# A change to a kernel

A Trainium2 kernel in raw Bass for eight cores. Each change is traced through the code before it is run; then its result is given, and at the end why.

## The inputs

From the reference program:

~~~python
D_MODEL = 1024
BATCH = 32
SEQ = 2048
DEPTH = 1
DEC_BATCH = 8
DEC_SEQ = 2048
PAST_LEN = 128
MLA_HEADS = 8
QK_NOPE = 128
QK_ROPE = 64
QK_HEAD = QK_NOPE + QK_ROPE
V_HEAD = 128
Q_LORA = 256
KV_LORA = 256
ROPE_THETA = 10000.0
Q_BLOCK = 128
CONV_DIM = 512
CONV_WIDTH = 31
D_FF = 4 * D_MODEL
EPS = 1e-6
IN_COLS = Q_LORA + KV_LORA + QK_ROPE + 2 * CONV_DIM + 2 * D_MODEL
SPLITS = [Q_LORA, Q_LORA + KV_LORA, Q_LORA + KV_LORA + QK_ROPE, Q_LORA + KV_LORA + QK_ROPE + 2 * CONV_DIM]
kernel_name = "gated_mla_conformer_encoder"
def setup_inputs(seed: int = 0) -> dict:
    key = jax.random.key(seed)
    ks = jax.random.split(key, 20)
    def w(k, shape, fan_in):
        return jax.random.normal(k, shape, jnp.float32) * (fan_in ** -0.5)
    def gain(k, shape):
        return 1.0 + 0.05 * jax.random.normal(k, shape, jnp.float32)
    def bias(k, shape):
        return 0.01 * jax.random.normal(k, shape, jnp.float32)
    L = DEPTH
    return {
        "x_prompt": jax.random.normal(ks[0], (BATCH, SEQ, D_MODEL), jnp.float32),
        "x_sample": jax.random.normal(ks[1], (DEC_BATCH, DEC_SEQ, D_MODEL), jnp.float32),
        "g_mix": gain(ks[2], (L, D_MODEL)),
        "w_in": w(ks[3], (L, D_MODEL, IN_COLS), D_MODEL),
        "g_q_lat": gain(ks[4], (L, Q_LORA)),
        "w_uq": w(ks[5], (L, Q_LORA, MLA_HEADS * QK_HEAD), Q_LORA),
        "g_kv_lat": gain(ks[6], (L, KV_LORA)),
        "w_ukv": w(ks[7], (L, KV_LORA, MLA_HEADS * (QK_NOPE + V_HEAD)), KV_LORA),
        "g_qk_q": gain(ks[8], (L, QK_HEAD)),
        "g_qk_k": gain(ks[9], (L, QK_HEAD)),
        "w_o_attn": w(ks[10], (L, MLA_HEADS * V_HEAD, D_MODEL), MLA_HEADS * V_HEAD),
        "w_dw": w(ks[11], (L, CONV_WIDTH, 1, CONV_DIM), CONV_WIDTH),
        "b_dw": bias(ks[12], (L, CONV_DIM)),
        "g_conv_ln": gain(ks[13], (L, CONV_DIM)),
        "b_conv_ln": bias(ks[14], (L, CONV_DIM)),
        "w_o_conv": w(ks[15], (L, CONV_DIM, D_MODEL), CONV_DIM),
        "w_out": w(ks[16], (L, D_MODEL, D_MODEL), D_MODEL),
        "g_ffn": gain(ks[17], (L, D_MODEL)),
        "w_ff1": w(ks[18], (L, D_MODEL, D_FF), D_MODEL),
        "w_ff2": w(ks[19], (L, D_FF, D_MODEL), D_FF),
    }
~~~

## The kernel

This version passes the check below. Parts that the changes do not touch are left out, as marked.

~~~python
import numpy as np
from contextlib import ExitStack
import concourse.bass as bass
import concourse.mybir as mybir
from concourse.bass_utils import run_bass_kernel_spmd
F32 = mybir.dt.float32
BF16 = mybir.dt.bfloat16
AF = mybir.ActivationFunctionType
ALU = mybir.AluOpType
D = 1024
H = 8
QKH = 192
QL = 256
KVL = 256
CD = 512
CW = 31
DFF = 4096
EPS = 1e-6
INC = 3648
QB = 512
NCORES = 8
RING = 3
RECIP_ACT = True
QUAD = None
def _dsize(dt):
    return mybir.dt.size(dt)
class Op:
    __slots__ = ("eng", "fn", "waits", "sig", "sigval", "dma_key", "dma_val")
class Sched:
    ENGS = ("pe", "act", "dve", "pool", "sp")
    def __init__(self, nc, es, tag):
        self.nc = nc
        self.es = es
        self.tag = tag
        self.streams = {e: [] for e in self.ENGS}
        self.recs = {}
        self.dma_cnt = {}
        self.nops = 0
# ... lines 39 to 57 left out
    def _scan(self, reg, is_write, deps, eng=None):
        name, lo, hi, p0, p1 = reg
        rr = name == "psum"
        for r in self.recs.get(name, ()):
            if r[0] < hi and lo < r[1] and r[2] < p1 and p0 < r[3]:
                if is_write or r[5] or (rr and r[4].eng != eng):
                    kind = "raw" if (r[5] and not is_write) else "other"
                    prev = deps.get(r[4])
                    if prev is None or kind == "raw":
                        deps[r[4]] = kind
    def _record(self, reg, op, is_write):
        name, lo, hi, p0, p1 = reg
        lst = self.recs.setdefault(name, [])
        if is_write:
            lst[:] = [r for r in lst if not (lo <= r[0] and r[1] <= hi and p0 <= r[2] and r[3] <= p1)]
        else:
            lst[:] = [r for r in lst if not (not r[5] and r[4].eng == op.eng and r[4].dma_key is None
                                             and op.dma_key is None
                                             and r[0] == lo and r[1] == hi and r[2] == p0 and r[3] == p1)]
        lst.append((lo, hi, p0, p1, op, is_write))
    def add(self, eng, fn, reads=(), writes=(), dma_key=None):
        op = Op()
        op.eng = eng
        op.fn = fn
        op.sig = False
        op.sigval = 0
        op.dma_key = dma_key
        op.dma_val = 0
        rregs = [g for g in (self.region(a) for a in reads) if g is not None]
        wregs = [g for g in (self.region(a) for a in writes) if g is not None]
        deps = {}
        for g in rregs:
            self._scan(g, False, deps, eng)
        for g in wregs:
            self._scan(g, True, deps, eng)
        waits = []
        for p, kind in deps.items():
            if p.dma_key is not None:
                waits.append(("dma", p.dma_key, 16 * self.dma_cnt[p.dma_key]))
            else:
                if p.eng == eng and eng == "pe":
                    continue
                p.sig = True
                waits.append(("eng", p))
        op.waits = waits
        for g in rregs:
            self._record(g, op, False)
        for g in wregs:
            self._record(g, op, True)
        if dma_key is not None:
            self.dma_cnt[dma_key] = self.dma_cnt.get(dma_key, 0) + 1
            op.dma_val = 16 * self.dma_cnt[dma_key]
        self.streams[eng].append(op)
        self.nops += 1
        return op
    def mm(self, out, lhsT, rhs, start, stop):
        self.add("pe", lambda e: e.matmul(out, lhsT=lhsT, rhs=rhs, start=start, stop=stop),
                 reads=[lhsT, rhs], writes=[out])
    def tr(self, out, in_, ident):
        self.add("pe", lambda e: e.transpose(out=out, in_=in_, identity=ident),
                 reads=[in_, ident], writes=[out])
    def act(self, out, in_, func, scale=1.0, bias=0.0, accum=None):
        reads = [in_]
        if not isinstance(scale, (int, float)):
            reads.append(scale)
        if not isinstance(bias, (int, float)):
            reads.append(bias)
        writes = [out] + ([accum] if accum is not None else [])
        kw = {}
        if accum is not None:
            kw["accum_out"] = accum
        self.add("act", lambda e: e.activation(out=out, in_=in_, func=func, scale=scale, bias=bias, **kw),
                 reads=reads, writes=writes)
    def rsqrt_act(self, out, in_, scale, eps):
        self.act(out, in_, AF.Ln, scale=scale, bias=eps)
        self.act(out, out, AF.Exp, scale=-0.5)
    def ts(self, eng, out, in0, s1, op0, s2=None, op1=None):
        reads = [in0]
        if not isinstance(s1, (int, float)):
            reads.append(s1)
        if s2 is not None and not isinstance(s2, (int, float)):
            reads.append(s2)
        kw = {}
        if op1 is not None:
            kw["op1"] = op1
        self.add(eng, lambda e: e.tensor_scalar(out=out, in0=in0, scalar1=s1, scalar2=s2, op0=op0, **kw),
                 reads=reads, writes=[out])
    def tt(self, eng, out, in0, in1, op):
        self.add(eng, lambda e: e.tensor_tensor(out=out, in0=in0, in1=in1, op=op),
                 reads=[in0, in1], writes=[out])
    def stt(self, out, in0, scalar, in1, op0, op1):
        reads = [in0, in1]
        if not isinstance(scalar, (int, float)):
            reads.append(scalar)
        self.add("dve", lambda e: e.scalar_tensor_tensor(out=out, in0=in0, scalar=scalar, in1=in1, op0=op0, op1=op1),
                 reads=reads, writes=[out])
    def copy(self, eng, out, in_):
        if eng == "act":
            self.add("act", lambda e: e.activation(out=out, in_=in_, func=AF.Copy), reads=[in_], writes=[out])
        else:
            self.add(eng, lambda e: e.tensor_copy(out=out, in_=in_), reads=[in_], writes=[out])
    def recip(self, out, in_, on_dve=False):
        if RECIP_ACT and not on_dve:
            self.act(out, in_, AF.Ln)
            self.act(out, out, AF.Exp, scale=-1.0)
        else:
            self.add("dve", lambda e: e.reciprocal(out=out, in_=in_), reads=[in_], writes=[out])
    def memset(self, eng, out, val):
        self.add(eng, lambda e: e.memset(out, val), writes=[out])
    def dma(self, out, in_, key, reads=(), writes=(), slow=False):
        kw = {"allow_slow_non_contiguous": True} if slow else {}
        self.add("sp", lambda e: e.dma_start(out=out, in_=in_, **kw), reads=reads, writes=writes, dma_key=key)
    def final_wait(self):
        op = Op()
        op.eng = "sp"
        op.fn = None
        op.sig = False
        op.sigval = 0
        op.dma_key = None
        op.dma_val = 0
        op.waits = [("dma", k, 16 * c) for k, c in self.dma_cnt.items()]
        self.streams["sp"].append(op)
    def emit(self):
        nc = self.nc
        es = self.es
        esem = {e: es.enter_context(nc.semaphore(f"{self.tag}_e_{e}")) for e in self.ENGS if e != "sp"}
        dsem = {}
        for i, k in enumerate(self.dma_cnt):
            dsem[k] = es.enter_context(nc.semaphore(f"{self.tag}_d{i}"))
        for e, ops in self.streams.items():
            n = 0
            for op in ops:
                if op.dma_key is None and op.sig:
                    n += 1
                    op.sigval = n
        def run(ename, eng):
            waited = {}
            for op in self.streams[ename]:
                for w in op.waits:
                    if w[0] == "dma":
                        sem, val, sid = dsem[w[1]], w[2], ("d", w[1])
                    else:
                        p = w[1]
                        sem, val, sid = esem[p.eng], p.sigval, ("e", p.eng)
                    if val > waited.get(sid, 0):
                        eng.wait_ge(sem, val)
                        waited[sid] = val
                if op.fn is None:
                    continue
                inst = op.fn(eng)
                if op.dma_key is not None:
                    inst.then_inc(dsem[op.dma_key], 16)
                elif op.sig:
                    inst.then_inc(esem[ename], 1)
        with nc.Block() as block:
            @block.tensor
            def _(e):
                run("pe", e)
            @block.scalar
            def _(e):
                run("act", e)
            @block.vector
            def _(e):
                run("dve", e)
            @block.gpsimd
            def _(e):
                run("pool", e)
            @block.sync
            def _(e):
                run("sp", e)
class BufPool:
    def __init__(self, items):
        self.free = list(items)
    def get(self):
        assert self.free, "buffer pool exhausted (emission-order bug)"
        return self.free.pop(0)
    def put(self, x):
        self.free.append(x)
    def take(self, x):
        for i, f in enumerate(self.free):
            if f is x:
                return self.free.pop(i)
        raise AssertionError("requested buffer not free (emission-order bug)")
class WStream:
    def __init__(self, sch, ring, units):
        self.sch = sch
        self.ring = ring
        self.units = units
        self.R = ring.shape[1]
        self.freeslots = list(range(self.R))
        self.next_load = 0
        self.next_get = 0
        self.loaded = {}
    def _pump(self):
        while self.freeslots and self.next_load < len(self.units):
            s = self.freeslots.pop(0)
            src = self.units[self.next_load]
            n = src.shape[1]
            self.sch.dma(out=self.ring[:, s, 0:n], in_=src, key=("w", s), writes=[self.ring[:, s, :]])
            self.loaded[self.next_load] = s
            self.next_load += 1
    def get(self):
        self._pump()
        i = self.next_get
        self.next_get += 1
        assert i in self.loaded, "weight ring too small for simultaneous units"
        s = self.loaded[i]
        return (i, self.ring[:, s, :])
    def done(self, h):
        s = self.loaded.pop(h[0])
        self.freeslots.append(s)
        self._pump()
def build_program(nseq, S, debug=(), stop=None):
    NT = S // 128
    NB = S // QB
    assert S % QB == 0
    nc = bass.Bass("TRN2", target_bir_lowering=False)
    def din(name, shape):
        return nc.dram_tensor(name, list(shape), F32, kind="ExternalInput").ap()
# ... lines 277 to 297 left out
    y_d = nc.dram_tensor("y", [nseq, S, D], F32, kind="ExternalOutput").ap()
    def scr(name, shape, dt=BF16):
        return nc.dram_tensor(name, list(shape), dt, kind="Internal").ap()
# ... lines 301 to 312 left out
    with ExitStack() as es:
        E = es.enter_context
        NSTG = 6
        stg = E(nc.sbuf_tensor("stg", [128, NSTG, 4096], F32))
        stb = E(nc.sbuf_tensor("stb", [128, NSTG, 4096], BF16))
        gc = E(nc.sbuf_tensor("gc", [128, 20], F32))
        tcs = E(nc.sbuf_tensor("tcs", [128, 2, NT, 64], F32))
        gro = E(nc.sbuf_tensor("gro", [128, 4, 64], F32))
        tqk = E(nc.sbuf_tensor("tqk", [128, 2, NT, 2, 64], F32))
        sch = Sched(nc, es, "p")
        sch.dma(out=gc[:, 0:8], in_=g_mix.rearrange("(k p) -> p k", p=128), key="gc", writes=[gc[:]], slow=True)
        sch.dma(out=gc[:, 8:16], in_=g_ffn.rearrange("(k p) -> p k", p=128), key="gc", writes=[gc[:]], slow=True)
        sch.dma(out=gc[:, 16:18], in_=g_q_lat.rearrange("(k p) -> p k", p=128), key="gc", writes=[gc[:]], slow=True)
        sch.dma(out=gc[:, 18:20], in_=g_kv_lat.rearrange("(k p) -> p k", p=128), key="gc", writes=[gc[:]], slow=True)
        sch.dma(out=tcs[:, 0, :, :], in_=cos_d.rearrange("(n p) d -> p n d", p=128), key="tc0", writes=[tcs[:, 0, :, :]])
        sch.dma(out=tcs[:, 1, :, :], in_=sin_d.rearrange("(n p) d -> p n d", p=128), key="tc1", writes=[tcs[:, 1, :, :]])
# ... lines 329 to 338 left out
        preps = []
        def prep(src, ncols, scale, stores, src_view=None):
            i = cnt[0] % NSTG
            cnt[0] += 1
            ceng = ("act", "dve", "act", "pool")[cnt[0] % 4]
            def do_load():
                dst = stg[:, i, 0:ncols] if src_view is None else src_view(stg[:, i, 0:ncols])
                sch.dma(out=dst, in_=src, key=("stg", i), writes=[stg[:, i, :]])
            def do_cast_store():
                if scale is not None:
                    sch.ts("dve", stb[:, i, 0:ncols], stg[:, i, 0:ncols], scale, ALU.mult)
                else:
                    sch.copy(ceng, stb[:, i, 0:ncols], stg[:, i, 0:ncols])
                for sv, dv in stores(stb[:, i, 0:ncols]):
                    sch.dma(out=dv, in_=sv, key=("stb", i), reads=[stb[:, i, :]])
# ... lines 354 to 358 left out
            def st_win(v, k=k):
                out = [(v[:, 0:256], sQ1[:, k * 256:(k + 1) * 256]),
                       (v[:, 256:576], sA1[:, k * 320:(k + 1) * 320])]
                for g in range(2):
                    for u in range(2):
                        out.append((v[:, 576 + g * 512 + u * 256:576 + g * 512 + (u + 1) * 256].rearrange("p (j n) -> p j n", j=2),
                                    sA2v[:, u, :, g, k, :]))
                for g in range(2):
                    out.append((v[:, 1600 + g * 1024:1600 + (g + 1) * 1024].rearrange("p (c n) -> p c n", n=128),
                                sMv[:, :, 12 + 8 * g + k, :]))
                return out
# ... lines 370 to 374 left out
            def st_ukv(v, k=k):
                v4 = v.rearrange("p (h g n) -> p h g n", h=8, g=2)
                d4 = sA3[:, k * 2048:(k + 1) * 2048].rearrange("p (g h n) -> p g h n", g=2, h=8)
                return [(v4[:, :, g, :], d4[:, g, :, :]) for g in range(2)]
# ... lines 379 to 396 left out
        ahead = NSTG - 1
        for idx in range(len(preps) + ahead):
            if idx < len(preps):
                preps[idx][0]()
            if idx >= ahead:
# ... lines 402 to 404 left out
    with ExitStack() as es:
        E = es.enter_context
        def sb(name, shape, dt):
            return E(nc.sbuf_tensor(name, list(shape), dt))
        KTn = sb("KTn", [128, 8, S], BF16)
        KTr = sb("KTr", [128, 2, S], BF16)
        Vt = sb("Vt", [128, NT, 1024], BF16)
        uT = sb("uT", [128, 4, S + 32], BF16)
        rk = sb("rk", [128, NT, 8], F32)
        wring = sb("wring", [128, RING, 4096], BF16)
        big = sb("big", [128, 16384], BF16)
        xT = sb("xT", [128, 8, QB], BF16)
        x1buf = sb("x1buf", [128, 4, 1024], F32)
        xn = sb("xn", [128, 2, 1024], BF16)
        latn = sb("latn", [128, 4, 256], BF16)
        latT = sb("latT", [128, 2, QB], BF16)
        tb = sb("tb", [128, 2048], BF16)
        qr = sb("qr", [128, 8, 64], BF16)
        krd = sb("krd", [128, 4, 128], BF16)
        tabs = sb("tabs", [128, 4, 2, 64], F32)
        gm = sb("gm", [128, 4, QB], F32)
        gsb = gm[:, 0:2, :]
        mtmp = gm[:, 2:4, :]
        cacc = gm
        psm = sb("psm", [128, 4, QB], BF16) if QUAD else None
        qlT_all = sb("qlT_all", [128, 2, S], BF16)
        latq = sb("latq", [128, 4, 256], BF16)
        rc = tb[:, 0:1024].bitcast(F32)
        lnT = sb("lnT", [128, 2, 512], BF16)
        junk = lnT[:, :, :].rearrange("p a n -> p (a n)")
        st = sb("st", [128, 256], F32)
        cst = sb("cst", [128, 64], F32)
        wdc = sb("wdc", [128, 4, CW], F32)
        ident = sb("ident", [128, 128], BF16)
        identf = sb("identf", [128, 128], F32)
        ones = sb("ones", [128, 128], BF16)
        psum = E(nc.psum_tensor("psum", [128, 8, 512], F32))
        hT = big[:, :].rearrange("p (k n) -> p k n", n=QB)
        QTn = big[:, 0:4096].rearrange("p (h n) -> p h n", n=QB)
        QTr = big[:, 4096:6144].rearrange("p (h n) -> p h n", n=QB)
        pring_v = big[:, 6144:10240].rearrange("p (h n) -> p h n", n=QB)
        attnT = big[:, 10240:14336].rearrange("p (h n) -> p h n", n=QB)
        uact = big[:, 14336:16384].rearrange("p (h n) -> p h n", n=QB)
        mT = QTn
        ss4 = st[:, 0:4]
        tmp4 = st[:, 4:8]
        rs4 = st[:, 8:12]
        ssQA = st[:, 216:224]
        tmpQA = st[:, 224:232]
        rsQA = st[:, 232:240]
        ssQ = ssQA[:, 0:4]
        ssA = ssQA[:, 4:8]
        rsQ = rsQA[:, 0:4]
        rsA = rsQA[:, 4:8]
        sskpe = st[:, 24:28]
        ssk = st[:, 32:64].rearrange("p (t h) -> p t h", h=8)
        zk = st[:, 64:96].rearrange("p (t h) -> p t h", h=8)
        ssq = st[:, 96:128].rearrange("p (t h) -> p t h", h=8)
        tmpq = st[:, 128:160].rearrange("p (t h) -> p t h", h=8)
        rq = st[:, 160:192].rearrange("p (t h) -> p t h", h=8)
        lsum = st[:, 192:196]
        lssq = st[:, 196:200]
        lmean = st[:, 200:204]
        lmsq = st[:, 204:208]
        lvar = st[:, 208:212]
        lrs = st[:, 212:216]
        mhalf = cst[:, 0:32]
        gqn = cst[:, 32:33]
        gkn = cst[:, 33:34]
        gln = cst[:, 36:40]
        bln = cst[:, 40:44]
        bdw = cst[:, 44:48]
        sch = Sched(nc, es, "m")
        pbank = [psum[:, i, :] for i in range(8)]
        ps = BufPool(pbank)
        pring = BufPool([pring_v[:, i, :] for i in range(8)])
        units = []
        for s in range(nseq):
            for b in range(NB):
                units += [sQ1, sA1, sA2[0], sA2[1], sA3]
            for b in range(NB):
                units += [sQ2] + [sM[c] for c in range(8)] + [sO[0], sO[1]]
                units += [sF1[u] for u in range(8)] + [sF2[u] for u in range(8)]
        W = WStream(sch, wring, units)
        def dbg(name, ap, dt=None):
            if name not in debug or name in dbg_out:
                return
            dt = dt or ap.dtype
            t = nc.dram_tensor("dbg_" + name, list(ap.shape), dt, kind="ExternalOutput").ap()
            dbg_out[name] = t
            sch.dma(out=t, in_=ap, key="dbg", reads=[ap])
        sch.memset("pool", ident[:], 0.0)
        sch.add("pool", lambda e: e.affine_select(out=ident[:], in_=ident[:], compare_op=ALU.not_equal, fill=1.0,
                                                  base=0, pattern=[[-1, 128]], channel_multiplier=1),
                reads=[ident[:]], writes=[ident[:]])
        sch.memset("pool", identf[:], 0.0)
        sch.add("pool", lambda e: e.affine_select(out=identf[:], in_=identf[:], compare_op=ALU.not_equal, fill=1.0,
                                                  base=0, pattern=[[-1, 128]], channel_multiplier=1),
                reads=[identf[:]], writes=[identf[:]])
        sch.memset("pool", ones[:], 1.0)
        sch.memset("pool", cst[:, 0:32], -0.5)
        sch.memset("pool", uT[:], 0.0)
        sch.memset("pool", KTr[:], 0.0)
        sch.dma(out=cst[:, 32:33], in_=g_qk_q[0:128].rearrange("(p o) -> p o", o=1), key="cst", writes=[cst[:, 32:64]], slow=True)
        sch.dma(out=cst[:, 33:34], in_=g_qk_k[0:128].rearrange("(p o) -> p o", o=1), key="cst", writes=[cst[:, 32:64]], slow=True)
        sch.dma(out=cst[:, 36:40], in_=g_conv_ln.rearrange("(i p) -> p i", p=128), key="cst", writes=[cst[:, 32:64]], slow=True)
        sch.dma(out=cst[:, 40:44], in_=b_conv_ln.rearrange("(i p) -> p i", p=128), key="cst", writes=[cst[:, 32:64]], slow=True)
        sch.dma(out=cst[:, 44:48], in_=b_dw.rearrange("(i p) -> p i", p=128), key="cst", writes=[cst[:, 32:64]], slow=True)
        wdr = mtmp[0:CW, 0, :]
        sch.dma(out=wdr, in_=w_dw, key="wdr", writes=[wdr])
        bk = ps.get()
        for i in range(4):
            sch.tr(bk[:, i * CW:(i + 1) * CW], mtmp[0:CW, 0, i * 128:(i + 1) * 128], identf[0:CW, 0:CW])
        sch.copy("dve", wdc[:], bk[:, 0:4 * CW].rearrange("p (i j) -> p i j", i=4))
        ps.put(bk)
        def load_x(s, b):
            for t in range(4):
                r0 = b * QB + t * 128
                sch.dma(out=x1buf[:, t, :], in_=x_d[s, r0:r0 + 128, :], key=("x", t), writes=[x1buf[:, t, :]])
        def norm_stats():
            for t in range(4):
                sch.act(junk[:, :], x1buf[:, t, :], AF.Square, accum=ss4[:, t:t + 1])
            sch.rsqrt_act(rs4, ss4, 1.0 / D, EPS)
        def norm_stats_tile(t):
            sch.act(junk[:, :], x1buf[:, t, :], AF.Square, accum=ss4[:, t:t + 1])
            sch.rsqrt_act(rs4[:, t:t + 1], ss4[:, t:t + 1], 1.0 / D, EPS)
        def norm_tile(t):
            i = t % 2
            sch.ts("dve", xn[:, i, :], x1buf[:, t, :], rs4[:, t:t + 1], ALU.mult)
            bT = ps.get()
            bTb = bT.bitcast(BF16)
            for k in range(8):
                sch.tr(bTb[:, k * 128:(k + 1) * 128], xn[:, i, k * 128:(k + 1) * 128], ident[:])
            sch.copy("act" if t % 2 else "dve", xT[:, :, t * 128:(t + 1) * 128],
                     bTb.rearrange("p (k n) -> p k n", n=128))
            ps.put(bT)
        def norm_T():
            norm_stats()
            for t in range(4):
                norm_tile(t)
        def phaseA(s, b):
            tok0 = b * QB
            sch.dma(out=tabs[:], in_=sTK[:, b * 4:(b + 1) * 4, :, :], key="tab", writes=[tabs[:]])
            has_next = b + 1 < NB
# ... lines 549 to 557 left out
            for t in range(4):
                bk = ps.get()
                banks.append(bk)
                xs = xT[:, :, t * 128:(t + 1) * 128]
                for k in range(8):
                    sch.mm(bk[:, 0:256], xs[:, k, :], wQ1[1][:, k * 256:(k + 1) * 256], k == 0, k == 7)
                for k in range(8):
                    sch.mm(bk[:, 256:512], xs[:, k, :], wA1[1][:, k * 320:k * 320 + 256], k == 0, k == 7)
                for k in range(8):
                    sch.mm(bky[:, t * 64:(t + 1) * 64], xs[:, k, :], wA1[1][:, k * 320 + 256:(k + 1) * 320], k == 0, k == 7)
                sch.act(junk[:, 0:256], bk[:, 0:256], AF.Square, accum=ssQ[:, t:t + 1])
                sch.act(junk[:, 256:512], bk[:, 256:512], AF.Square, accum=ssA[:, t:t + 1])
                sch.act(junk[:, 512:576], bky[:, t * 64:(t + 1) * 64], AF.Square, accum=sskpe[:, t:t + 1])
            W.done(wQ1)
            W.done(wA1)
            sch.rsqrt_act(rsQA, ssQA, 1.0 / KVL, EPS)
            t1 = mtmp[:, 0, 0:256].rearrange("p (t d) -> p t d", d=64)
            t2 = mtmp[:, 0, 256:512].rearrange("p (t d) -> p t d", d=64)
            ky4 = bky[:, 0:256].rearrange("p (t d) -> p t d", d=64)
            sch.tt("dve", t1, ky4, tabs[:, :, 0, :], ALU.mult)
            sch.tt("dve", t2[:, :, 0:32], ky4[:, :, 32:64], tabs[:, :, 1, 0:32], ALU.mult)
            sch.tt("dve", t2[:, :, 32:64], ky4[:, :, 0:32], tabs[:, :, 1, 32:64], ALU.mult)
            ps.put(bky)
            krd4 = krd[:, :, :].rearrange("p t (r d) -> p t r d", r=2)
            sch.tt("dve", krd4[:, :, 0, :], t1, t2, ALU.add)
            sch.tt("dve", krd4[:, :, 1, :], t1, t2, ALU.add)
            for t in range(4):
                bk = banks[t]
                sch.ts("dve", latn[:, t, :], bk[:, 256:512], rsA[:, t:t + 1], ALU.mult)
                sch.ts("dve", latq[:, t, :], bk[:, 0:256], rsQ[:, t:t + 1], ALU.mult)
                ps.put(bk)
            def conv_pair(wA2, j, i):
                ba = ps.get()
                bg = ps.get()
                for k in range(8):
                    o = ((j * 2 + 1) * 8 + k) * 128
                    sch.mm(bg[:, :], wA2[1][:, o:o + 128], xT[:, k, :], k == 0, k == 7)
                for k in range(8):
                    o = ((j * 2 + 0) * 8 + k) * 128
                    sch.mm(ba[:, :], wA2[1][:, o:o + 128], xT[:, k, :], k == 0, k == 7)
                sch.act(gsb[:, j, :], bg[:, :], AF.Sigmoid)
                sch.tt("dve", uT[:, i, 16 + tok0:16 + tok0 + QB], ba[:, :], gsb[:, j, :], ALU.mult)
                ps.put(ba)
                ps.put(bg)
            def lat_T(t):
                bT = ps.get()
                bTb = bT.bitcast(BF16)
                sch.tr(bTb[:, 0:128], latn[:, t, 0:128], ident[:])
                sch.tr(bTb[:, 128:256], latn[:, t, 128:256], ident[:])
                sch.tr(bTb[:, 256:384], krd[:, t, :], ident[:])
                sch.tr(bTb[:, 384:512], latq[:, t, 0:128], ident[:])
                sch.tr(bTb[:, 512:640], latq[:, t, 128:256], ident[:])
                sch.copy("act", latT[:, :, t * 128:(t + 1) * 128], bTb[:, 0:256].rearrange("p (c n) -> p c n", n=128))
                sch.copy("act", KTr[0:64, 0, tok0 + t * 128:tok0 + (t + 1) * 128], bTb[0:64, 256:384])
                sch.copy("act", KTr[64:128, 1, tok0 + t * 128:tok0 + (t + 1) * 128], bTb[64:128, 256:384])
                sch.copy("dve", qlT_all[:, :, tok0 + t * 128:tok0 + (t + 1) * 128],
                         bTb[:, 384:640].rearrange("p (c n) -> p c n", n=128))
                ps.put(bT)
            wA2a = W.get()
# ... lines 617 to 625 left out
            def kv_front(t):
                tile = b * 4 + t
                bks = [ps.get(), ps.get()]
                bvs = [ps.get(), ps.get()]
                for hf in range(2):
                    for c in range(2):
                        sch.mm(bks[hf][:, :], latT[:, c, t * 128:(t + 1) * 128],
                               wA3[1][:, c * 2048 + hf * 512:c * 2048 + (hf + 1) * 512], c == 0, c == 1)
                for hf in range(2):
                    for c in range(2):
                        sch.mm(bvs[hf][:, :], latT[:, c, t * 128:(t + 1) * 128],
# ... lines 637 to 641 left out
                for hf in range(2):
                    sch.copy("dve", tb[:, o + hf * 512:o + (hf + 1) * 512], bks[hf][:, :])
                    sch.copy("act", Vt[:, tile, hf * 512:(hf + 1) * 512], bvs[hf][:, :])
                for x in bks + bvs:
                    ps.put(x)
            def kv_back(t):
                o = (t % 2) * 1024
                bT = ps.get()
                bTb = bT.bitcast(BF16)
                for h in range(8):
                    sch.tr(bTb[:, h * 128:(h + 1) * 128], tb[:, o + h * 128:o + (h + 1) * 128], ident[:])
                sch.ts("dve", KTn[:, :, tok0 + t * 128:tok0 + (t + 1) * 128],
                       bTb.rearrange("p (h n) -> p h n", n=128), gkn, ALU.mult)
                ps.put(bT)
            conv_pair(wA2b, 0, 2)
# ... lines 657 to 670 left out
                norm_tile(3)
                if b + 2 < NB:
                    load_x(s, b + 2)
            kv_front(3)
            kv_back(2)
            kv_back(3)
            W.done(wA3)
            for t in range(4):
                sch.ts("dve", zk[:, t, :], ssk[:, t, :], sskpe[:, t:t + 1], ALU.add, QKH * EPS, ALU.add)
            sch.rsqrt_act(rk[:, b * 4:(b + 1) * 4, :], zk, 1.0, 0.0)
        def phaseBC(s, b):
            tok0 = b * QB
            sch.dma(out=tabs[:], in_=sTQ[:, b * 4:(b + 1) * 4, :, :], key="tab", writes=[tabs[:]])
            wQ2 = W.get()
            tb3 = tb[:, 0:1536].rearrange("p (h d) -> p h d", d=QKH)
            xnf = xn[:, :, :].rearrange("p a n -> p (a n)").bitcast(F32)
            t1 = xnf[:, 0:512].rearrange("p (h d) -> p h d", d=64)
            t2 = xnf[:, 512:1024].rearrange("p (h d) -> p h d", d=64)
            qb = {}
            qsets = [(0, 1, 2), (3, 4, 5)]
            conv_ops = [(j, i) for j in range(CW) for i in range(4)]
            conv_pos = [0]
            def conv_emit(nmax):
                while nmax > 0 and conv_pos[0] < len(conv_ops):
                    j, i = conv_ops[conv_pos[0]]
                    conv_pos[0] += 1
                    nmax -= 1
                    src = uT[:, i, tok0 + j + 1:tok0 + j + 1 + QB]
                    if j == 0:
                        sch.ts("dve", cacc[:, i, :], src, wdc[:, i, 0:1], ALU.mult, bdw[:, i:i + 1], ALU.add)
                    else:
                        sch.stt(cacc[:, i, :], src, wdc[:, i, j:j + 1], cacc[:, i, :], ALU.mult, ALU.add)
            def q_stage1(t):
                idx = qsets[t % 2]
                bq = [ps.take(pbank[i]) for i in idx]
                qv = psum[:, idx[0]:idx[0] + 3, :].rearrange("p b n -> p (b n)")
                qb[t] = (bq, qv)
                for j in range(3):
                    for c in range(2):
                        sch.mm(bq[j][:, :], qlT_all[:, c, tok0 + t * 128:tok0 + (t + 1) * 128],
                               wQ2[1][:, c * 1536 + j * 512:c * 1536 + (j + 1) * 512], c == 0, c == 1)
                for h in range(8):
                    jo = (h % 5) * QKH
                    sch.act(junk[:, jo:jo + QKH], qv[:, h * QKH:(h + 1) * QKH], AF.Square, accum=ssq[:, t, h:h + 1])
                sch.rsqrt_act(rq[:, t, :], ssq[:, t, :], 1.0 / QKH, EPS)
            def q_stage2(t):
                bq, qv = qb.pop(t)
                for h in range(8):
                    if h % 2 == 0:
                        sch.ts("dve", tb[:, h * QKH:(h + 1) * QKH], qv[:, h * QKH:(h + 1) * QKH], rq[:, t, h:h + 1], ALU.mult)
                    else:
                        sch.act(tb[:, h * QKH:(h + 1) * QKH], qv[:, h * QKH:(h + 1) * QKH], AF.Copy, scale=rq[:, t, h:h + 1])
                for x in bq:
                    ps.put(x)
                cosb = tabs[:, t, 0:1, :].broadcast_to([128, 8, 64])
                sch.tt("dve", t1, tb3[:, :, 128:192], cosb, ALU.mult)
                sch.tt("dve", t2[:, :, 0:32], tb3[:, :, 160:192], tabs[:, t, 1:2, 0:32].broadcast_to([128, 8, 32]), ALU.mult)
                sch.tt("dve", t2[:, :, 32:64], tb3[:, :, 128:160], tabs[:, t, 1:2, 32:64].broadcast_to([128, 8, 32]), ALU.mult)
                sch.tt("dve", qr[:, :, :], t1, t2, ALU.add)
                bT = ps.take(pbank[6])
                bTb = bT.bitcast(BF16)
                for h in range(8):
                    sch.tr(bTb[:, h * 128:(h + 1) * 128], tb3[:, h, 0:128], ident[:])
                bT2 = ps.take(pbank[7])
                bT2b = bT2.bitcast(BF16)
                qr2 = qr[:, :, :].rearrange("p h d -> p (h d)")
                for p in range(4):
                    sch.tr(bT2b[:, p * 128:(p + 1) * 128], qr2[:, p * 128:(p + 1) * 128], ident[:])
                conv_emit(4)
                sch.ts("dve", QTn[:, :, t * 128:(t + 1) * 128], bTb.rearrange("p (h n) -> p h n", n=128), gqn, ALU.mult)
                ps.put(bT)
                sch.copy("act", QTr[:, :, t * 128:(t + 1) * 128], bT2b[:, 0:512].rearrange("p (h n) -> p h n", n=128))
                ps.put(bT2)
            q_stage1(0)
# ... lines 745 to 752 left out
            LA = 4
            acc = {}
            pslots = {}
            def qk(i):
                h, kt = steps[i]
                bs = ps.get()
                sch.mm(bs[:, :], KTn[:, h, kt * 128:(kt + 1) * 128], QTn[:, h, :], True, False)
                sch.mm(bs[:, :], KTr[:, h % 2, kt * 128:(kt + 1) * 128], QTr[:, h // 2, :], False, True)
                p = pring.get()
                pslots[i] = p
                sch.act(p, bs[:, :], AF.Exp, scale=rk[:, kt, h:h + 1])
                ps.put(bs)
            quad = {}
            qcnt = [0]
            def pv(i):
                h, kt = steps[i]
                if kt == 0:
                    acc[h] = (ps.get(), ps.get())
                ao, asum = acc[h]
                p = pslots.pop(i)
                sch.mm(ao[:, :], Vt[:, kt, h * 128:(h + 1) * 128], p, kt == 0, kt == NT - 1)
                if QUAD:
                    quad.setdefault(h, []).append(p)
                    if kt % 4 == 3:
# ... lines 777 to 779 left out
                        qcnt[0] += 1
                        sch.tt(QUAD, sa, p0, p1, ALU.add)
                        sch.tt(QUAD, sb_, p2, p3, ALU.add)
                        sch.tt(QUAD, sa, sa, sb_, ALU.add)
                        sch.mm(asum[:, :], ones[:], sa, kt == 3, kt == NT - 1)
                        for x in (p0, p1, p2, p3):
                            pring.put(x)
                else:
                    sch.mm(asum[:, :], ones[:], p, kt == 0, kt == NT - 1)
                    pring.put(p)
                if kt % 4 == 3:
                    conv_emit(5)
                if kt == NT - 1:
                    sch.recip(rc, asum[:, :], on_dve=(h >= H - 2))
                    sch.tt("dve", attnT[:, h, :], ao[:, :], rc, ALU.mult)
                    ps.put(ao)
                    ps.put(asum)
                    del acc[h]
            def ln_part1(t):
                i2 = t % 2
                bk = ps.get()
                for i in range(4):
                    sch.tr(bk[:, i * 128:(i + 1) * 128], cacc[:, i, t * 128:(t + 1) * 128], identf[:])
                sch.act(lnT[:, i2, :], bk[:, :], AF.Identity, accum=lsum[:, t:t + 1])
                sch.act(lnT[:, i2, :], bk[:, :], AF.Square, accum=lssq[:, t:t + 1])
                c = slice(t, t + 1)
                sch.ts("dve", lmean[:, c], lsum[:, c], 1.0 / CD, ALU.mult)
                sch.tt("dve", lmsq[:, c], lmean[:, c], lmean[:, c], ALU.mult)
                sch.ts("dve", lvar[:, c], lssq[:, c], 1.0 / CD, ALU.mult, EPS, ALU.add)
                sch.tt("dve", lvar[:, c], lvar[:, c], lmsq[:, c], ALU.subtract)
                sch.rsqrt_act(lrs[:, c], lvar[:, c], 1.0, 0.0)
                sch.ts("dve", lnT[:, i2, :], bk[:, :], lmean[:, c], ALU.subtract, lrs[:, c], ALU.mult)
                ps.put(bk)
            def ln_part2(t):
                i2 = t % 2
                bT = ps.get()
                bTb = bT.bitcast(BF16)
                for i in range(4):
                    sch.tr(bTb[:, i * 128:(i + 1) * 128], lnT[:, i2, i * 128:(i + 1) * 128], ident[:])
                for i in range(4):
                    sch.act(uact[:, i, t * 128:(t + 1) * 128], bTb[:, i * 128:(i + 1) * 128], AF.Silu,
                            scale=gln[:, i:i + 1], bias=bln[:, i:i + 1])
                ps.put(bT)
            ln_at = {}
            for t in range(4):
                p1 = (H - 2) * NT + LA + 1 + t * (NT // 2)
                ln_at.setdefault(p1, []).append((1, t))
                ln_at.setdefault(p1 + 7, []).append((2, t))
            ln_done = set()
            def ln_run(part, t):
                if (part, t) in ln_done:
                    return
                ln_done.add((part, t))
                if part == 1:
                    if t == 0:
                        conv_emit(10 ** 6)
                    ln_part1(t)
                else:
                    ln_part2(t)
            n = len(steps)
            for i in range(n + LA):
                if i < n:
# ... lines 842 to 857 left out
            dbg("cacc", cacc[:])
            dbg("uact", uact)
            for c in range(8):
                wM = W.get()
                bga, bgc, bao, bco = ps.get(), ps.get(), ps.get(), ps.get()
                for k in range(8):
                    sch.mm(bga[:, :], wM[1][:, (12 + k) * 128:(13 + k) * 128], xT[:, k, :], k == 0, k == 7)
                for k in range(8):
                    sch.mm(bgc[:, :], wM[1][:, (20 + k) * 128:(21 + k) * 128], xT[:, k, :], k == 0, k == 7)
                for k in range(8):
                    sch.mm(bao[:, :], wM[1][:, k * 128:(k + 1) * 128], attnT[:, k, :], k == 0, k == 7)
                for k in range(4):
                    sch.mm(bco[:, :], wM[1][:, (8 + k) * 128:(9 + k) * 128], uact[:, k, :], k == 0, k == 3)
                W.done(wM)
                sch.act(gsb[:, 0, :], bga[:, :], AF.Sigmoid)
                sch.act(gsb[:, 1, :], bgc[:, :], AF.Sigmoid)
                sch.tt("dve", mtmp[:, 0, :], bao[:, :], gsb[:, 0, :], ALU.mult)
                sch.tt("dve", mtmp[:, 1, :], bco[:, :], gsb[:, 1, :], ALU.mult)
                sch.tt("pool", mT[:, c, :], mtmp[:, 0, :], mtmp[:, 1, :], ALU.add)
                for x in (bga, bgc, bao, bco):
                    ps.put(x)
            dbg("mT", mT)
            wO = [W.get(), W.get()]
            for t in range(4):
                for hf in range(2):
                    bk = ps.get()
                    for k in range(8):
                        sch.mm(bk[:, :], mT[:, k, t * 128:(t + 1) * 128], wO[hf][1][:, k * 512:(k + 1) * 512], k == 0, k == 7)
                    sch.tt("dve", x1buf[:, t, hf * 512:(hf + 1) * 512], bk[:, :], x1buf[:, t, hf * 512:(hf + 1) * 512], ALU.add)
                    ps.put(bk)
                norm_stats_tile(t)
                if t >= 2:
                    norm_tile(t - 2)
            norm_tile(2)
            norm_tile(3)
            W.done(wO[0])
            W.done(wO[1])
            dbg("x1", x1buf[:])
            for u in range(8):
                wF = W.get()
                for m in range(4):
                    bk = ps.get()
                    for k in range(8):
                        sch.mm(bk[:, :], wF[1][:, k * 512 + m * 128:k * 512 + (m + 1) * 128], xT[:, k, :], k == 0, k == 7)
                    j = m % 2
                    sch.act(mtmp[:, j, :], bk[:, :], AF.Relu)
                    ps.put(bk)
                    sch.tt("pool", hT[:, u * 4 + m, :], mtmp[:, j, :], mtmp[:, j, :], ALU.mult)
                W.done(wF)
            yb = [ps.get() for _ in range(8)]
            for u in range(8):
                wF = W.get()
                for kk in range(4):
                    k = u * 4 + kk
                    for t in range(4):
                        for hf in range(2):
                            sch.mm(yb[t * 2 + hf][:, :], hT[:, k, t * 128:(t + 1) * 128],
                                   wF[1][:, kk * 1024 + hf * 512:kk * 1024 + (hf + 1) * 512], k == 0, k == 31)
                W.done(wF)
            for t in range(4):
                for hf in range(2):
                    sch.tt("dve", x1buf[:, t, hf * 512:(hf + 1) * 512], yb[t * 2 + hf][:, :],
                           x1buf[:, t, hf * 512:(hf + 1) * 512], ALU.add)
                    ps.put(yb[t * 2 + hf])
                r0 = tok0 + t * 128
                sch.dma(out=y_d[s, r0:r0 + 128, :], in_=x1buf[:, t, :], key=("y", t), reads=[x1buf[:, t, :]])
# ... lines 924 to 946 left out
def rope_tables(S):
    inv_freq = (1.0 / (np.float32(10000.0) ** (np.arange(0, 64, 2, dtype=np.float32) / np.float32(64)))).astype(np.float32)
    pos = np.arange(S, dtype=np.float32)
    ang = pos[:, None] * inv_freq[None, :]
    ang = np.concatenate([ang, ang], axis=-1).astype(np.float32)
    cos = np.cos(ang).astype(np.float32)
    sin = np.sin(ang).astype(np.float32)
    sin_s = sin.copy()
    sin_s[:, 0:32] = -sin_s[:, 0:32]
    return cos, sin_s
WNAMES = ["g_mix", "w_in", "g_q_lat", "w_uq", "g_kv_lat", "w_ukv", "g_qk_q", "g_qk_k", "w_o_attn", "w_dw", "b_dw",
          "g_conv_ln", "b_conv_ln", "w_o_conv", "w_out", "g_ffn", "w_ff1", "w_ff2"]
def weight_map(inputs):
    m = {}
    for n in WNAMES:
        a = np.asarray(inputs[n], dtype=np.float32)
        a = a[0]
        if n == "w_dw":
            a = a.reshape(CW, CD)
        m[n] = np.ascontiguousarray(a)
    return m
_PROG = {}
def kernel(**inputs):
    xp = np.asarray(inputs["x_prompt"], dtype=np.float32)
    xs = np.asarray(inputs["x_sample"], dtype=np.float32)
    S = xp.shape[1]
# ... lines 973 to 993 left out
~~~

## The check

Each version is built for the chip and then run in the instruction-level simulator with its race detector on. The run must end, and the outputs must be finite and agree with the reference within bounds. A version can fail by a data race, a semaphore race, a deadlock, NaN or inf, wrong values, a read of memory that it has not written, or a refusal by the build. The simulator fills memory that was never written with NaN and refuses most reads of bytes that still belong to an earlier tile.

## Change 1, to the kernel above

~~~diff
--- before.py
+++ after.py
@@ -20,7 +20,6 @@
 QB = 512
 NCORES = 8
 RING = 3
-RECIP_ACT = True
 QUAD = None
 def _dsize(dt):
     return mybir.dt.size(dt)
@@ -128,9 +127,12 @@
             kw["accum_out"] = accum
         self.add("act", lambda e: e.activation(out=out, in_=in_, func=func, scale=scale, bias=bias, **kw),
                  reads=reads, writes=writes)
-    def rsqrt_act(self, out, in_, scale, eps):
-        self.act(out, in_, AF.Ln, scale=scale, bias=eps)
-        self.act(out, out, AF.Exp, scale=-0.5)
+    def rsqrt(self, out, in_, scale, eps):
+        if scale != 1.0 and eps:
+            self.ts("dve", out, in_, scale, ALU.mult, eps, ALU.add)
+            self.ts("pool", out, out, -0.5, ALU.pow)
+        else:
+            self.ts("pool", out, in_, eps, ALU.add, -0.5, ALU.pow)
     def ts(self, eng, out, in0, s1, op0, s2=None, op1=None):
         reads = [in0]
         if not isinstance(s1, (int, float)):
@@ -156,12 +158,8 @@
             self.add("act", lambda e: e.activation(out=out, in_=in_, func=AF.Copy), reads=[in_], writes=[out])
         else:
             self.add(eng, lambda e: e.tensor_copy(out=out, in_=in_), reads=[in_], writes=[out])
-    def recip(self, out, in_, on_dve=False):
-        if RECIP_ACT and not on_dve:
-            self.act(out, in_, AF.Ln)
-            self.act(out, out, AF.Exp, scale=-1.0)
-        else:
-            self.add("dve", lambda e: e.reciprocal(out=out, in_=in_), reads=[in_], writes=[out])
+    def recip(self, out, in_):
+        self.add("dve", lambda e: e.reciprocal(out=out, in_=in_), reads=[in_], writes=[out])
     def memset(self, eng, out, val):
         self.add(eng, lambda e: e.memset(out, val), writes=[out])
     def dma(self, out, in_, key, reads=(), writes=(), slow=False):
@@ -431,6 +429,7 @@
         latq = sb("latq", [128, 4, 256], BF16)
         rc = tb[:, 0:1024].bitcast(F32)
         lnT = sb("lnT", [128, 2, 512], BF16)
+        lnh = xn[:, :, :].rearrange("p a n -> p (a n)").bitcast(F32).rearrange("p (a i n) -> p a i n", a=2, n=128)
         junk = lnT[:, :, :].rearrange("p a n -> p (a n)")
         st = sb("st", [128, 256], F32)
         cst = sb("cst", [128, 64], F32)
@@ -471,8 +470,8 @@
         mhalf = cst[:, 0:32]
         gqn = cst[:, 32:33]
         gkn = cst[:, 33:34]
-        gln = cst[:, 36:40]
-        bln = cst[:, 40:44]
+        gln = cst[:, 48:52]
+        bln = cst[:, 52:56]
         bdw = cst[:, 44:48]
         sch = Sched(nc, es, "m")
         pbank = [psum[:, i, :] for i in range(8)]
@@ -515,7 +514,8 @@
         bk = ps.get()
         for i in range(4):
             sch.tr(bk[:, i * CW:(i + 1) * CW], mtmp[0:CW, 0, i * 128:(i + 1) * 128], identf[0:CW, 0:CW])
-        sch.copy("dve", wdc[:], bk[:, 0:4 * CW].rearrange("p (i j) -> p i j", i=4))
+        sch.ts("dve", wdc[:], bk[:, 0:4 * CW].rearrange("p (i j) -> p i j", i=4), 0.5, ALU.mult)
+        sch.ts("dve", cst[:, 48:56], cst[:, 36:44], 0.5, ALU.mult)
         ps.put(bk)
         def load_x(s, b):
             for t in range(4):
@@ -524,10 +524,10 @@
         def norm_stats():
             for t in range(4):
                 sch.act(junk[:, :], x1buf[:, t, :], AF.Square, accum=ss4[:, t:t + 1])
-            sch.rsqrt_act(rs4, ss4, 1.0 / D, EPS)
+            sch.rsqrt(rs4, ss4, 1.0 / D, EPS)
         def norm_stats_tile(t):
             sch.act(junk[:, :], x1buf[:, t, :], AF.Square, accum=ss4[:, t:t + 1])
-            sch.rsqrt_act(rs4[:, t:t + 1], ss4[:, t:t + 1], 1.0 / D, EPS)
+            sch.rsqrt(rs4[:, t:t + 1], ss4[:, t:t + 1], 1.0 / D, EPS)
         def norm_tile(t):
             i = t % 2
             sch.ts("dve", xn[:, i, :], x1buf[:, t, :], rs4[:, t:t + 1], ALU.mult)
@@ -570,7 +570,7 @@
                 sch.act(junk[:, 512:576], bky[:, t * 64:(t + 1) * 64], AF.Square, accum=sskpe[:, t:t + 1])
             W.done(wQ1)
             W.done(wA1)
-            sch.rsqrt_act(rsQA, ssQA, 1.0 / KVL, EPS)
+            sch.rsqrt(rsQA, ssQA, 1.0 / KVL, EPS)
             t1 = mtmp[:, 0, 0:256].rearrange("p (t d) -> p t d", d=64)
             t2 = mtmp[:, 0, 256:512].rearrange("p (t d) -> p t d", d=64)
             ky4 = bky[:, 0:256].rearrange("p (t d) -> p t d", d=64)
@@ -595,8 +595,8 @@
                 for k in range(8):
                     o = ((j * 2 + 0) * 8 + k) * 128
                     sch.mm(ba[:, :], wA2[1][:, o:o + 128], xT[:, k, :], k == 0, k == 7)
-                sch.act(gsb[:, j, :], bg[:, :], AF.Sigmoid)
-                sch.tt("dve", uT[:, i, 16 + tok0:16 + tok0 + QB], ba[:, :], gsb[:, j, :], ALU.mult)
+                sch.act(gsb[:, j, :], bg[:, :], AF.Tanh, scale=0.5)
+                sch.stt(uT[:, i, 16 + tok0:16 + tok0 + QB], gsb[:, j, :], 1.0, ba[:, :], ALU.add, ALU.mult)
                 ps.put(ba)
                 ps.put(bg)
             def lat_T(t):
@@ -677,7 +677,7 @@
             W.done(wA3)
             for t in range(4):
                 sch.ts("dve", zk[:, t, :], ssk[:, t, :], sskpe[:, t:t + 1], ALU.add, QKH * EPS, ALU.add)
-            sch.rsqrt_act(rk[:, b * 4:(b + 1) * 4, :], zk, 1.0, 0.0)
+            sch.rsqrt(rk[:, b * 4:(b + 1) * 4, :], zk, 1.0, 0.0)
         def phaseBC(s, b):
             tok0 = b * QB
             sch.dma(out=tabs[:], in_=sTQ[:, b * 4:(b + 1) * 4, :, :], key="tab", writes=[tabs[:]])
@@ -712,7 +712,7 @@
                 for h in range(8):
                     jo = (h % 5) * QKH
                     sch.act(junk[:, jo:jo + QKH], qv[:, h * QKH:(h + 1) * QKH], AF.Square, accum=ssq[:, t, h:h + 1])
-                sch.rsqrt_act(rq[:, t, :], ssq[:, t, :], 1.0 / QKH, EPS)
+                sch.rsqrt(rq[:, t, :], ssq[:, t, :], 1.0 / QKH, EPS)
             def q_stage2(t):
                 bq, qv = qb.pop(t)
                 for h in range(8):
@@ -790,7 +790,7 @@
                 if kt % 4 == 3:
                     conv_emit(5)
                 if kt == NT - 1:
-                    sch.recip(rc, asum[:, :], on_dve=(h >= H - 2))
+                    sch.recip(rc, asum[:, :])
                     sch.tt("dve", attnT[:, h, :], ao[:, :], rc, ALU.mult)
                     ps.put(ao)
                     ps.put(asum)
@@ -807,7 +807,7 @@
                 sch.tt("dve", lmsq[:, c], lmean[:, c], lmean[:, c], ALU.mult)
                 sch.ts("dve", lvar[:, c], lssq[:, c], 1.0 / CD, ALU.mult, EPS, ALU.add)
                 sch.tt("dve", lvar[:, c], lvar[:, c], lmsq[:, c], ALU.subtract)
-                sch.rsqrt_act(lrs[:, c], lvar[:, c], 1.0, 0.0)
+                sch.rsqrt(lrs[:, c], lvar[:, c], 1.0, 0.0)
                 sch.ts("dve", lnT[:, i2, :], bk[:, :], lmean[:, c], ALU.subtract, lrs[:, c], ALU.mult)
                 ps.put(bk)
             def ln_part2(t):
@@ -816,9 +816,13 @@
                 bTb = bT.bitcast(BF16)
                 for i in range(4):
                     sch.tr(bTb[:, i * 128:(i + 1) * 128], lnT[:, i2, i * 128:(i + 1) * 128], ident[:])
+                hf3 = lnh[:, 0, :, :]
+                tf3 = lnh[:, 1, :, :]
                 for i in range(4):
-                    sch.act(uact[:, i, t * 128:(t + 1) * 128], bTb[:, i * 128:(i + 1) * 128], AF.Silu,
-                            scale=gln[:, i:i + 1], bias=bln[:, i:i + 1])
+                    sch.ts("dve", hf3[:, i, :], bTb[:, i * 128:(i + 1) * 128], gln[:, i:i + 1], ALU.mult,
+                           bln[:, i:i + 1], ALU.add)
+                sch.act(tf3, hf3, AF.Tanh)
+                sch.stt(uact[:, :, t * 128:(t + 1) * 128], tf3, 1.0, hf3, ALU.add, ALU.mult)
                 ps.put(bT)
             ln_at = {}
             for t in range(4):
@@ -869,10 +873,10 @@
                 for k in range(4):
                     sch.mm(bco[:, :], wM[1][:, (8 + k) * 128:(9 + k) * 128], uact[:, k, :], k == 0, k == 3)
                 W.done(wM)
-                sch.act(gsb[:, 0, :], bga[:, :], AF.Sigmoid)
-                sch.act(gsb[:, 1, :], bgc[:, :], AF.Sigmoid)
-                sch.tt("dve", mtmp[:, 0, :], bao[:, :], gsb[:, 0, :], ALU.mult)
-                sch.tt("dve", mtmp[:, 1, :], bco[:, :], gsb[:, 1, :], ALU.mult)
+                sch.act(gsb[:, 0, :], bga[:, :], AF.Tanh, scale=0.5)
+                sch.act(gsb[:, 1, :], bgc[:, :], AF.Tanh, scale=0.5)
+                sch.stt(mtmp[:, 0, :], gsb[:, 0, :], 1.0, bao[:, :], ALU.add, ALU.mult)
+                sch.stt(mtmp[:, 1, :], gsb[:, 1, :], 1.0, bco[:, :], ALU.add, ALU.mult)
                 sch.tt("pool", mT[:, c, :], mtmp[:, 0, :], mtmp[:, 1, :], ALU.add)
                 for x in (bga, bgc, bao, bco):
                     ps.put(x)
@@ -883,7 +887,8 @@
                     bk = ps.get()
                     for k in range(8):
                         sch.mm(bk[:, :], mT[:, k, t * 128:(t + 1) * 128], wO[hf][1][:, k * 512:(k + 1) * 512], k == 0, k == 7)
-                    sch.tt("dve", x1buf[:, t, hf * 512:(hf + 1) * 512], bk[:, :], x1buf[:, t, hf * 512:(hf + 1) * 512], ALU.add)
+                    sch.stt(x1buf[:, t, hf * 512:(hf + 1) * 512], bk[:, :], 0.5, x1buf[:, t, hf * 512:(hf + 1) * 512],
+                            ALU.mult, ALU.add)
                     ps.put(bk)
                 norm_stats_tile(t)
                 if t >= 2:
~~~

### Trace

1. The hunks in order.
- `RECIP_ACT = True` is removed.
- `rsqrt_act` (ACT Ln, then Exp) becomes `rsqrt`: DVE scale-and-add then POOL pow, or one POOL add-and-pow.
- `recip` becomes a DVE `reciprocal` for every head.
- New `lnh`, a float32 view of `xn` with axes a=2, i, n=128.
- `gln` and `bln` move from `cst[:, 36:44]` to `cst[:, 48:56]`.
- `wdc` is evacuated with a factor 0.5, and a new DVE op writes `cst[:, 48:56]`.
- `norm_stats`, `norm_stats_tile`, rsQA, `rk`, `rq` and `lrs` call `rsqrt`.
- `conv_pair`: Sigmoid becomes Tanh at scale 0.5, and the product becomes an `stt` into `uT`.
- The attention end drops `on_dve`.
- `ln_part2`: Silu becomes DVE `ts` ×4, one ACT Tanh, one DVE `stt`.
- The gates in the c loop use Tanh and `stt`. The residual add after `wO` becomes `stt` with 0.5.
No semaphore is named by hand, and no pool or SBUF allocation changes.

2. `rsqrt` values. With `scale != 1.0 and eps`, DVE writes `in*scale + eps` to `out`, then POOL raises it to -0.5. This covers 1/D, 1/KVL and 1/QKH with EPS=1e-6. The other branch serves `rk` and `lrs` with eps 0.0: `(in + 0.0)^-0.5`. The old form was exp(-0.5·ln(scale·in+eps)), the same number. `zk` already has `QKH * EPS` added, and `lvar` already has EPS. Both are positive bar cancellation in a variance, which the old Ln needed too. No call has scale != 1 with eps 0, the combination that would lose the scale.

3. Is POOL legal on these operands? The tensors are slices of `st` (`rs4`, `rsQA`, `zk`, `rq`, `lvar`, `lrs`) and of `rk`, all `sb(...)` float32. The Trainium skill's PSUM page bars GpSimd from PSUM, and none of these is PSUM. Shapes match: `zk` is [128,4,8] and `rk[:, b*4:(b+1)*4, :]` is [128,4,8]. Immediates are floats, so `reads` has only `in0`. The form `scalar2=None` with one op occurs already in `ts` calls. Whether ALU.pow is available on POOL the Trainium skill does not say; this stays a small residual risk of refusal.

4. Ordering of the new POOL op. For `rs4[:, 0:1]` in `norm_stats_tile(0)`: ACT Square writes `ss4[:, 0:1]`, DVE reads it and writes `rs4[:, 0:1]`, POOL reads and writes it, and DVE `ts` in `norm_tile(0)` reads it as a scalar. In `add`, each non-DMA producer found by `_scan` gets `p.sig = True` and `waits.append(("eng", p))`; the only skip is `p.eng == eng and eng == "pe"`. So DVE waits on ACT, POOL on DVE, DVE on POOL. The engine-attached `then_inc(esem[ename], 1)` fires on the producer. Is a record lost when POOL's in-place write replaces DVE's? `_record` deletes covered records, but POOL has already waited on them, so a later reader needs only POOL. Closed for t=0, 2 and 3. `region` is partly left out, so its exact byte arithmetic is not judged.

5. POOL after POOL. In `phaseBC`, POOL now interleaves pow ops with `mT` adds and `hT` products. The GPSIMD page warns that a Pool instruction reading another core's partitions needs a wait. These ops are elementwise on the same partitions, and `_scan` makes a same-engine wait anyway. No cross-partition read arises.

6. `recip`. The DVE op reads `asum[:, :]`, [128,512] float32 in PSUM, and writes `rc`, which is `tb[:, 0:1024]` as float32, 512 elements. The next op reads `ao` from PSUM and `rc` from SBUF: one PSUM input. Head 0 of a block overwrites `tb`, last read by PE transposes of `q_stage2(3)`; that WAR is found by `_scan`. For head 1, `rc` is rewritten after a DVE read, with a same-engine wait. The remaining printed call passes no `on_dve`. Closed.

7. Constants. Five DMAs with key "cst" declare `cst[:, 32:64]`. The new DVE op reads `cst[:, 36:44]`, which lies in that range, so it waits on "cst" for 16·5 = 80. All five are issued before it, so 80 means all landed and no later DMA can fill the count. It writes columns 48 to 55, and `cst` has 64. The DMAs fill 32, 33 and 36 to 47, so nothing collides with 48:56. `bdw` stays at 44:48, unhalved. Later readers of `gln` find this DVE write. No byte is read unwritten.

8. The conv scale. σ(z) = (tanh(z/2)+1)/2, so `uT` = (tanh+1)·ba is twice the old value. The zero padding of `uT` is unaffected. `wdc` holds 0.5·w for all 31 taps, through the one evacuation of `bk[:, 0:4 * CW]`, 124 columns. Tap 0 is `src*wdc + bdw`; taps 1, 15 and 30 add `src*wdc`. The sum is Σw·u + b as before, with bias once. bfloat16 doubling loses nothing. The `stt` has `gsb` in SBUF and `ba` in PSUM, one PSUM input. The order `ALU.add` then `ALU.mult` gives (gsb+1)·ba.

9. `lnh` shape and life. `xn` has 2·1024 bfloat16, 1024 float32, and 2·4·128 = 1024. `hf3` and `tf3` are [128,4,128] each, 2 KiB apart. Who else uses `xn` then? `t1` and `t2` in `q_stage2`, and `norm_tile`. In the printed code `t1` and `t2` are consumed by the `qr` add inside the same call, and `norm_tile` writes and transposes at once. `ln_part2` runs from step 6·NT+LA+1+7 on, or in omitted lines after the loop; either way no printed value in `xn` is awaited across it. With t=0, the DVE writes to `hf3` wait on prior readers. For t=1, `hf3` rewrite waits on ACT Tanh and DVE `stt` of t=0. For t=3, `norm_tile(0)` later overwrites after DVE and ACT reads. Are the slices `hf3[:, i, :]` all written before Tanh? i=0..3 cover 512 elements. Closed.

10. `ln_part2` algebra. hf = (g/2)·x + b/2 = y/2. The result is (tanh(y/2)+1)·y/2 = y·σ(y), Silu. The Tanh has scale 1.0, right since hf is already halved. `uact` out is [128,4,128] strided bfloat16; inputs match. Bank `bT` is released after the DVE reads; a later PE writer waits on them through `_scan`.

11. Gates and residual. `mtmp[:, 0]` = 2σ·bao, `mtmp[:, 1]` = 2σ·bco, so `mT` is doubled. The `stt` after `wO` computes bk·0.5 + x1buf, restoring the scale; in0 is PSUM and in1 SBUF. The FFN add is not scaled, rightly, since `hT` comes from normalised x1. `gsb` and `mtmp` are separate halves of `gm`, as before; `cacc` was consumed by `ln_part1` transposes, and the overwrite waits on them.

12. Liveness and pools. Each new wait names an op already added, so no cycle arises. `ps.get`/`ps.put` order is unchanged, and the same number of banks is open.

13. Omitted lines: `phaseA`, `kv_front`, `emit`, `kernel` and `region` are partly unseen, and a surviving old name there cannot be excluded. The printed call sites are all converted. The riskiest new access is `lnh` over `xn`, closed by `_scan` through `waits.append(("eng", p))` and by the lack of live data. The residual risk is POOL pow support and, less, bounds on tanh accuracy. The forecast is a pass.

Verdict before the run: it passes the check (chance of passing: 88 in 100).

### Result

The version was refused by the build.

~~~text
AssertionError: tensor_scalar on nc.gpsimd: op0=pow and op1=bypass must each be one of bypass, add, subtract, mult, max, min, is_equal, is_gt, is_ge, is_le, is_lt, the Pool engine's TENSOR_SCALAR op set (neuron-cc: NCC_IXCG966 "Instruction engine check failed (Pool)"; a bit-vector op pair is a Vector-engine-only form there, NCC_IBIR766). not_equal and the bit-vector ops run on nc.vector.tensor_scalar; divide, pow, mod and abs_max on neither engine's tensor_scalar
  line 220, in emit: @block.gpsimd
  line 222, in _: run("pool", e)
  line 205, in run: inst = op.fn(eng)
  line 145, in <lambda>: self.add(eng, lambda e: e.tensor_scalar(out=out, in0=in0, scalar1=s1, scalar2=s2, op0=op0, **kw),
~~~

## Trying a fix

The message refuses a `tensor_scalar` on `nc.gpsimd` with op0=pow and op1=bypass: Pool's TENSOR_SCALAR set has no pow. The line is the change's `self.ts("pool", out, out, -0.5, ALU.pow)` in `rsqrt`; `ts` passes the pow to `tensor_scalar` as op0. Step 3 only left pow as a risk. The other branch, `self.ts("pool", out, in_, eps, ALU.add, -0.5, ALU.pow)`, has the same slip as its op1, and moving either to DVE would not help, since pow is on neither engine's `tensor_scalar`. A repair has to supply the power -0.5 by another instruction without bringing Ln back to ACT. The kernel already fills `mhalf`, 32 columns of `cst`, with -0.5 and never uses it. A Pool `tensor_tensor` can take it as the exponent operand; the widest operand, `zk`, has 4·8 = 32 elements.

~~~diff
--- before.py
+++ after.py
@@ -129,9 +129,13 @@
                  reads=reads, writes=writes)
     def rsqrt(self, out, in_, scale, eps):
-        if scale != 1.0 and eps:
+        src = in_
+        if scale != 1.0 or eps:
             self.ts("dve", out, in_, scale, ALU.mult, eps, ALU.add)
-            self.ts("pool", out, out, -0.5, ALU.pow)
+            src = out
+        if len(out.shape) == 3:
+            mh = self.mhalf.rearrange("p (t h) -> p t h", h=out.shape[2])
         else:
-            self.ts("pool", out, in_, eps, ALU.add, -0.5, ALU.pow)
+            mh = self.mhalf[:, 0:out.shape[1]]
+        self.tt("pool", out, src, mh, ALU.pow)
     def ts(self, eng, out, in0, s1, op0, s2=None, op1=None):
         reads = [in0]
@@ -475,4 +479,5 @@
         bdw = cst[:, 44:48]
         sch = Sched(nc, es, "m")
+        sch.mhalf = mhalf
         pbank = [psum[:, i, :] for i in range(8)]
         ps = BufPool(pbank)
~~~

No `tensor_scalar` carries pow any more, in either branch. The exponent views match the outputs: 1, 4 or 8 columns, or [128,4,8] for `rk`. The Pool memset of `mhalf` precedes every use, and `add` records it as a read, so the waits follow. The chief risk is that `tensor_tensor` on Pool refuses pow as well, since the message speaks only of `tensor_scalar`. A later build check hidden by this refusal is a smaller risk. Chance of passing: 72 in 100.

The patched version passed the check.

The run confirms that Pool's `tensor_tensor` takes pow with a tensor exponent and that values and order hold; it did not run on a chip. The patch cures the fault for the check and gives up nothing of the change: Ln stays off ACT. The hunks were tested only together. "never uses it" goes too far: no printed line reads `mhalf`, and left-out lines cannot be judged.

## Why change 1 failed

The rule comes from the build's message: each of op0 and op1 must be in the op set that the engine's `tensor_scalar` accepts, and pow is outside it on Pool and on Vector alike. That the same power is accepted as a `tensor_tensor` on Pool comes from the passing run. Before the change these lines were protected because `rsqrt_act` used Ln and Exp on ACT and asked no `tensor_scalar` for a power.

On a chip. The build refuses this version, so no program exists and nothing reaches a chip.

The trace in hindsight. Step 3 went wrong. It asked whether ALU.pow is available on POOL and left that as "a small residual risk of refusal". It backed the form with "occurs already in `ts` calls", but the printed older `ts` calls run on DVE and use mult, add or subtract; none uses pow and none runs on Pool. A precedent for the argument form says nothing about the op or the engine, so it gave no ground for calling the risk small.

The printed code held a clue: `mhalf = cst[:, 0:32]` and `sch.memset("pool", cst[:, 0:32], -0.5)` prepare 32 columns of -0.5 that no printed line reads. A tensor of exponents is what a `tensor_tensor` pow needs, and it suggests that the immediate form was not available. The clue was not proof; the patched version then passed with it.

Step 13 repeated the doubt but still forecast a pass at 88. It also lists `emit` among the parts that are partly unseen, but `emit` is printed whole. The numbers of steps 7, 8 and 9 recount correctly: 80 for "cst", 124 columns for `wdc`, 1024 float32 in `lnh`. The run of the patched version showed no second fault.

To carry over. When a change gives a `tensor_scalar` a new op or moves it to another engine, check each of op0 and op1 against that instruction's op set on that engine; pow is refused on both Pool's and Vector's `tensor_scalar`, while the patched version's Pool `tensor_tensor` with a tensor of exponents is accepted.
